# A small chained Pool instruction ahead of every accumulating weight DMA

A Trainium2 kernel in raw Bass, reviewed for correctness before it was run.

## The reference

~~~python
import jax, jax.numpy as jnp
from jax import lax
import numpy as np
D_MODEL = 1024
BATCH = 1
SEQ = 512
DEPTH = 1
DEC_BATCH = 1
DEC_SEQ = 32
PAST_LEN = 256
CHUNK = 64
N_META = 16
D_CONV = D_MODEL
CONV_K = 31
N_HEADS = 16
HEAD_DIM = D_MODEL // N_HEADS
D_ATTN = N_HEADS * HEAD_DIM
D_FF = 4 * D_MODEL
Q_BLOCK = 128
EPS = 1e-6
ATTN_SCALE = HEAD_DIM ** -0.5
OFF_Q = 2 * D_CONV
OFF_K = OFF_Q + D_ATTN
OFF_V = OFF_K + D_ATTN
OFF_G = OFF_V + D_ATTN
D_IN = OFF_G + 2 * D_MODEL
kernel_name = "stickbreak_conformer_hybrid_step"
def _rmsnorm(x, g):
    xf = x.astype(jnp.float32)
    y = xf * lax.rsqrt(jnp.mean(xf * xf, axis=-1, keepdims=True) + EPS)
    return (y * g.astype(jnp.float32)).astype(x.dtype)
def _layernorm(x, g, b):
    xf = x.astype(jnp.float32)
    xc = xf - jnp.mean(xf, axis=-1, keepdims=True)
    var = jnp.mean(xc * xc, axis=-1, keepdims=True)
    y = xc * lax.rsqrt(var + EPS) * g.astype(jnp.float32) + b.astype(jnp.float32)
    return y.astype(x.dtype)
def _in_proj(h, w_in):
    p = h @ w_in
    lead = p.shape[:-1]
    glu = p[..., :D_CONV] * jax.nn.sigmoid(p[..., D_CONV:OFF_Q])
    q = p[..., OFF_Q:OFF_K].reshape(*lead, N_HEADS, HEAD_DIM)
    k = p[..., OFF_K:OFF_V].reshape(*lead, N_HEADS, HEAD_DIM)
    v = p[..., OFF_V:OFF_G].reshape(*lead, N_HEADS, HEAD_DIM)
    return glu, q, k, v, p[..., OFF_G:]
def _conv_branch(ctx, w_dw, b_dw, g_ln, b_ln, w_pw2):
    y = lax.conv_general_dilated(ctx, w_dw[:, None, :].astype(ctx.dtype), window_strides=(1,), padding='VALID',
                                 dimension_numbers=('NWC', 'WIO', 'NWC'), feature_group_count=D_CONV)
    y = y + b_dw
    return jax.nn.silu(_layernorm(y, g_ln, b_ln)) @ w_pw2
def _stick_breaking(q, k, v, q_pos, k_pos):
    z = jnp.einsum('bqhd,bkhd->bhqk', q.astype(jnp.float32), k.astype(jnp.float32)) * ATTN_SCALE
    mask = k_pos[None, :] < q_pos[:, None]
    log_1m = jnp.where(mask, jax.nn.log_sigmoid(-z), 0.0)
    tail = lax.cumsum(log_1m, axis=3, reverse=True) - log_1m
    a = jnp.where(mask, jnp.exp(jax.nn.log_sigmoid(z) + tail), 0.0)
    return jnp.einsum('bhqk,bkhd->bqhd', a, v.astype(jnp.float32)).astype(v.dtype)
def _sb_prompt(q, k, v):
    B, T = q.shape[:2]
    n_blk = -(-T // Q_BLOCK)
    pad = n_blk * Q_BLOCK - T
    q_blocks = jnp.pad(q, ((0, 0), (0, pad), (0, 0), (0, 0)))
    q_blocks = q_blocks.reshape(B, n_blk, Q_BLOCK, N_HEADS, HEAD_DIM).transpose(1, 0, 2, 3, 4)
    k_pos = jnp.arange(T, dtype=jnp.int32)
    starts = jnp.arange(n_blk, dtype=jnp.int32) * Q_BLOCK
    def one_block(args):
        qb, s0 = args
        return _stick_breaking(qb, k, v, s0 + jnp.arange(Q_BLOCK, dtype=jnp.int32), k_pos)
    out = lax.map(one_block, (q_blocks, starts))
    out = out.transpose(1, 0, 2, 3, 4).reshape(B, n_blk * Q_BLOCK, N_HEADS, HEAD_DIM)
    return out[:, :T]
def _merge(conv_out, attn_out, gates, w_out):
    g_conv = jax.nn.sigmoid(gates[..., :D_MODEL])
    g_attn = jax.nn.sigmoid(gates[..., D_MODEL:])
    mixed = g_conv * conv_out + g_attn * attn_out.reshape(*attn_out.shape[:-2], D_ATTN)
    return mixed @ w_out
def _mlp(x, g, w_up, w_down):
    h = _rmsnorm(x, g)
    return jnp.square(jax.nn.relu(h @ w_up)) @ w_down
def _prompt_layer(x, g_mix, w_in, w_dw, b_dw, g_ln, b_ln, w_pw2, w_out, g_mlp, w_up, w_down):
    glu, q, k, v, gates = _in_proj(_rmsnorm(x, g_mix), w_in)
    ctx = jnp.pad(glu, ((0, 0), (CONV_K - 1, 0), (0, 0)))
    conv_out = _conv_branch(ctx, w_dw, b_dw, g_ln, b_ln, w_pw2)
    attn_out = _sb_prompt(q, k, v)
    x = x + _merge(conv_out, attn_out, gates, w_out)
    x = x + _mlp(x, g_mlp, w_up, w_down)
    return x, k, v, glu[:, -(CONV_K - 1):]
def _sample_layer(x, meta_x, cache_k, cache_v, cache_conv,
                  g_mix, w_in, w_dw, b_dw, g_ln, b_ln, w_pw2, w_out, g_mlp, w_up, w_down):
    B, S, _ = x.shape
    P = cache_k.shape[1]
    glu, q, k, v, gates = _in_proj(_rmsnorm(x, g_mix), w_in)
    ctx = jnp.concatenate([cache_conv.astype(glu.dtype), glu], axis=1)
    conv_out = _conv_branch(ctx, w_dw, b_dw, g_ln, b_ln, w_pw2)
    kv_meta = _rmsnorm(meta_x, g_mix) @ w_in[:, OFF_K:OFF_G]
    k_meta = jnp.broadcast_to(kv_meta[:, :D_ATTN].reshape(1, N_META, N_HEADS, HEAD_DIM), (B, N_META, N_HEADS, HEAD_DIM))
    v_meta = jnp.broadcast_to(kv_meta[:, D_ATTN:].reshape(1, N_META, N_HEADS, HEAD_DIM), (B, N_META, N_HEADS, HEAD_DIM))
    k_all = jnp.concatenate([k_meta.astype(k.dtype), cache_k.astype(k.dtype), k], axis=1)
    v_all = jnp.concatenate([v_meta.astype(v.dtype), cache_v.astype(v.dtype), v], axis=1)
    L = N_META + P + S
    q_pos = N_META + P + jnp.arange(S, dtype=jnp.int32)
    attn_out = _stick_breaking(q, k_all, v_all, q_pos, jnp.arange(L, dtype=jnp.int32))
    x = x + _merge(conv_out, attn_out, gates, w_out)
    x = x + _mlp(x, g_mlp, w_up, w_down)
    return x, k, v, ctx[:, -(CONV_K - 1):]
def setup_inputs(seed: int = 0) -> dict:
    key = jax.random.key(seed)
    ks = jax.random.split(key, 20)
    nrm = jax.random.normal
    f32 = jnp.float32
    return {
        "x_prompt": nrm(ks[0], (BATCH, SEQ, D_MODEL), f32),
        "x_sample": nrm(ks[1], (DEC_BATCH, DEC_SEQ, D_MODEL), f32),
        "cache_k": nrm(ks[2], (DEPTH, DEC_BATCH, PAST_LEN, N_HEADS, HEAD_DIM), f32),
        "cache_v": nrm(ks[3], (DEPTH, DEC_BATCH, PAST_LEN, N_HEADS, HEAD_DIM), f32),
        "cache_conv": 0.5 * nrm(ks[4], (DEPTH, DEC_BATCH, CONV_K - 1, D_CONV), f32),
        "meta": nrm(ks[5], (N_META, D_MODEL), f32),
        "g_mix": 1.0 + 0.1 * nrm(ks[6], (DEPTH, D_MODEL), f32),
        "w_in": nrm(ks[7], (DEPTH, D_MODEL, D_IN), f32) * D_MODEL ** -0.5,
        "w_dw": nrm(ks[8], (DEPTH, CONV_K, D_CONV), f32) * CONV_K ** -0.5,
        "b_dw": 0.02 * nrm(ks[9], (DEPTH, D_CONV), f32),
        "g_ln_conv": 1.0 + 0.1 * nrm(ks[10], (DEPTH, D_CONV), f32),
        "b_ln_conv": 0.02 * nrm(ks[11], (DEPTH, D_CONV), f32),
        "w_pw2": nrm(ks[12], (DEPTH, D_CONV, D_MODEL), f32) * D_CONV ** -0.5,
        "w_out": nrm(ks[13], (DEPTH, D_MODEL, D_MODEL), f32) * D_MODEL ** -0.5,
        "g_mlp": 1.0 + 0.1 * nrm(ks[14], (DEPTH, D_MODEL), f32),
        "w_up": nrm(ks[15], (DEPTH, D_MODEL, D_FF), f32) * D_MODEL ** -0.5,
        "w_down": nrm(ks[16], (DEPTH, D_FF, D_MODEL), f32) * D_FF ** -0.5,
        "g_final": 1.0 + 0.1 * nrm(ks[17], (D_MODEL,), f32),
    }
def reference(x_prompt, x_sample, cache_k, cache_v, cache_conv, meta, g_mix, w_in, w_dw, b_dw,
              g_ln_conv, b_ln_conv, w_pw2, w_out, g_mlp, w_up, w_down, g_final):
    assert x_sample.shape[1] <= CHUNK
    B = x_prompt.shape[0]
    meta_p = jnp.broadcast_to(meta.astype(x_prompt.dtype)[None], (B, N_META, D_MODEL))
    xp = jnp.concatenate([meta_p, x_prompt], axis=1)
    xs = x_sample
    meta_x = meta.astype(x_sample.dtype)
    kp, vp, cp, ks_, vs_, cs_ = [], [], [], [], [], []
    for l in range(DEPTH):
        layer_w = (g_mix[l], w_in[l], w_dw[l], b_dw[l], g_ln_conv[l], b_ln_conv[l],
                   w_pw2[l], w_out[l], g_mlp[l], w_up[l], w_down[l])
        xp, k_l, v_l, c_l = _prompt_layer(xp, *layer_w)
        kp.append(k_l); vp.append(v_l); cp.append(c_l)
        xs, k_l, v_l, c_l = _sample_layer(xs, meta_x, cache_k[l], cache_v[l], cache_conv[l], *layer_w)
        ks_.append(k_l); vs_.append(v_l); cs_.append(c_l)
        if l + 1 < DEPTH:
            meta_x = _prompt_layer(meta_x[None], *layer_w)[0][0]
    y_prompt = _rmsnorm(xp, g_final)[:, N_META:]
    y_sample = _rmsnorm(xs, g_final)
    new_k_prompt = jnp.stack(kp)
    new_v_prompt = jnp.stack(vp)
    new_conv_prompt = jnp.stack(cp)
    new_k_sample = jnp.stack(ks_)
    new_v_sample = jnp.stack(vs_)
    new_conv_sample = jnp.stack(cs_)
    return (y_prompt, y_sample, new_k_prompt, new_v_prompt, new_conv_prompt, new_k_sample, new_v_sample, new_conv_sample)
_drawn_inputs = setup_inputs
def setup_inputs(seed=0):
    import zlib
    import numpy as np
    out = dict(_drawn_inputs(seed))
    spreads = {}
    factors = {'b_dw': 4.637, 'b_ln_conv': 8.0}
    for name, (base, spread) in spreads.items():
        noise = np.random.default_rng([zlib.crc32(name.encode()), seed]).standard_normal(out[name].shape)
        drawn = base * np.exp(spread * noise) if base else spread * noise
        out[name] = __import__('jax').numpy.asarray(drawn.astype(out[name].dtype))
    for name, factor in factors.items():
        out[name] = (out[name] * factor).astype(out[name].dtype)
    return out
~~~

## The kernel before

This version passed the check below.

Parts that the change does not touch are left out, as marked.

~~~python
from contextlib import ExitStack
import concourse.bass as bass
from concourse import mybir
P = 128
ACT = mybir.ActivationFunctionType
ALU = mybir.AluOpType
F32 = mybir.dt.float32
F32R = mybir.dt.float32r
BF16 = mybir.dt.bfloat16
D = 1024
KC = D // P
HEADS, HD = 16, 64
META, SEQ, DEC = 16, 512, 32
PAST = 256
TAPS = 31
PAD = TAPS - 1
FF = 4 * D
EPS = 1e-6
TOK = META + SEQ + DEC
OUTTOK = SEQ + DEC
HALF, HALFO = TOK // 2, OUTTOK // 2
KEYS = 5 * P
NEG = -1e30
LOOP_UNITS = 6
N_LOOP = KC * LOOP_UNITS
RING_LOOP, RING = 3, 4
GROUPS_PER_STAGE = KC // 4
ROUNDS = 4
N_GROUPS = (3 + 2 * ROUNDS) * GROUPS_PER_STAGE
T_Q, T_K, T_KC, T_V, T_VT, T_A, T_B, T_G = range(8)
LOOP_TILES = 8
X_TILES = 5
X_EMPTIED = (3, 2)
FIRST_POST = X_TILES + KC * LOOP_TILES + 1
WARM_UP = 16
KT = [(0, 0, 512, 0), (1, 0, 400, 112), (2, 0, 272, 240), (2, 304, 144, 368)]
LAST, N_LAST = (1, 400), META + DEC
S_CACHE0, S_CACHE1, S_OWN = (2, 272), (2, 448), (1, 416)
BANKS = (0, 2, 1)
BANK_COLS = (512, 448, 480)
S_PV = 448
def build(nc, x_prompt, x_sample, cache_k, cache_v, cache_conv, meta, g_mix, w_in, w_dw, b_dw,
          g_ln_conv, b_ln_conv, w_pw2, w_out, g_mlp, w_up, w_down, g_final,
          y_prompt, y_sample, new_k_prompt, new_v_prompt, new_conv_prompt,
          new_k_sample, new_v_sample, new_conv_sample):
    xp, xs = x_prompt[0], x_sample[0]
    def weight(w, name):
        return w.rearrange("(k p) (n c) -> p k n c", p=P, c=P)
    win_v = weight(w_in[0], "in")
    wpw_v = weight(w_pw2[0], "pw2")
    wout_v = weight(w_out[0], "out")
    wup_v = weight(w_up[0], "up")
    wdown_v = w_down[0].rearrange("(r k p) (n c) -> p r k n c", p=P, k=KC, c=P)
    ck_v = cache_k[0, 0].rearrange("(t p) h d -> p t (h d)", p=P).rearrange("p t (n c) -> p t n c", c=P)
    cv_v = cache_v[0, 0].rearrange("(t p) h d -> p t (h d)", p=P).rearrange("p t (n c) -> p t n c", c=P)
    def rows(o):
        return o[0, 0].rearrange("t h d -> t (h d)").rearrange("t (n c) -> t n c", c=P)
    nkp, nvp, nks, nvs = rows(new_k_prompt), rows(new_v_prompt), rows(new_k_sample), rows(new_v_sample)
    ncp = new_conv_prompt[0, 0].rearrange("t (n c) -> t n c", c=P)
    ncs = new_conv_sample[0, 0].rearrange("t (n c) -> t n c", c=P)
    with ExitStack() as ctx:
        def sb(name, shape, dt=F32, where=ctx):
            return where.enter_context(nc.sbuf_tensor(name, shape, dt))
        def sem(name):
            return ctx.enter_context(nc.semaphore(name))
        w_raw = sb("w_raw", [P, RING, KC, P])
        w_hi = sb("w_hi", [P, RING, KC, P], F32R)
        w_lo = sb("w_lo", [P, RING, KC, P], F32R)
        xT = sb("xT", [P, KC, TOK])
        r_hi = sb("r_hi", [P, KC, TOK], F32R)
        r_lo = sb("r_lo", [P, KC, TOK], F32R)
        ident = sb("ident", [P, P])
        ident_b = sb("ident_b", [P, P], BF16)
        ones = sb("ones", [P, P])
        tri = sb("tri", [P, P], F32R)
        negones = sb("negones", [P, P], F32R)
        own_all = sb("own_all", [P, P], F32R)
        own_own = sb("own_own", [P, P], F32R)
        cache_meta = sb("cache_meta", [P, P], F32R)
        neg_diag = sb("neg_diag", [P, P], BF16)
        neg_last = sb("neg_last", [P, N_LAST], BF16)
        cw = sb("cw", [P, KC, PAD + TAPS])
        vecs = sb("vecs", [P, 6 * KC])
        eps_col = sb("eps_col", [P, 1])
        rstd_tok = sb("rstd_tok", [P, 5])
        rstd = sb("rstd", [P, TOK])
        keys = ExitStack()
        k_hi = sb("k_hi", [P, TOK], F32R, where=keys)
        k_lo = sb("k_lo", [P, TOK], F32R, where=keys)
        keys.close()
        n32 = sb("n32", [P, 2, TOK])
        sq = n32[:].rearrange("p a c -> p (a c)")[:, 0:D]
        S1, S2, CC = slice(0, 400), slice(400, 672), slice(672, 704)
        SUMS = 704
        def ring_end(buf):
            return buf[:, RING_LOOP].rearrange("p k c -> p (k c)")[:, 0:SUMS]
        sums, sums_hi, sums_lo = ring_end(w_raw), ring_end(w_hi), ring_end(w_lo)
        def vec(n, k):
            return vecs[:, n * KC + k:n * KC + k + 1]
        G_MIX, B_DW, G_LN, B_LN, G_MLP, G_FINAL = range(6)
        late = ExitStack()
        u_hi = sb("u_hi", [P, KC, OUTTOK], F32R, where=late)
        u_lo = sb("u_lo", [P, KC, OUTTOK], F32R, where=late)
        late.close()
        mid = ExitStack()
        yconv = sb("yconv", [P, KC, OUTTOK], where=mid)
        mixed = sb("mixed", [P, KC, OUTTOK], where=mid)
        sum_y = sb("sum_y", [P, OUTTOK], where=mid)
        loop = ExitStack()
        vT = sb("vT", [P, KEYS], where=loop)
        ck_tok = sb("ck_tok", [P, 2, P], where=loop)
        start = ExitStack()
        x_tok = sb("x_tok", [P, 5, D], where=start)
        cw_rows = sb("cw_rows", [PAD + TAPS, D], where=start)
        vec_rows = sb("vec_rows", [6 * KC, P], where=start)
        mat_f = sb("mat_f", [P, 5, P], where=start)
        diag = sb("diag", [P, 5, P], where=start)
        start.close()
        qT = sb("qT", [P, OUTTOK], where=loop)
        ckT = sb("ckT", [P, 2 * P], where=loop)
        a_sb = sb("a_sb", [P, TOK], where=loop)
        gate_b = sb("gate_b", [P, TOK], where=loop)
        sp = sb("sp", [P, 3, 512], where=loop)
        ez = sb("ez", [P, 3, 512], where=loop)
        sp_hi = sb("sp_hi", [P, 3, 512], F32R, where=loop)
        sp_lo = sb("sp_lo", [P, 3, 512], F32R, where=loop)
        heads2 = (sp, ez)
        kT = sb("kT", [P, KEYS], where=loop)
        v_tok = sb("v_tok", [P, 5, P], where=loop)
        k_tok = sb("k_tok", [P, 5, P], where=loop)
        glu_tok = sb("glu_tok", [92, P], where=loop)
        cv_tok = sb("cv_tok", [P, 2, P], where=loop)
        CTX_CACHE = PAD + META + SEQ
        CTX_S = CTX_CACHE + PAD
        CONV_COLS = CTX_S + DEC - META - PAD
        conv_in = sb("conv_in", [P, CTX_S + DEC], where=loop)
        acc = sb("acc", [P, 2, CONV_COLS], where=loop)
        cw_cur = sb("cw_cur", [P, PAD + TAPS], where=loop)
        bdw_cur = sb("bdw_cur", [P, 1], where=loop)
        gate_a = sb("gate_a", [P, OUTTOK], where=loop)
        q_hi = sb("q_hi", [P, OUTTOK], F32R, where=loop)
        q_lo = sb("q_lo", [P, OUTTOK], F32R, where=loop)
        loop.close()
        post = ExitStack()
        gate_c = sb("gate_c", [P, KC, OUTTOK], where=post)
        part = sb("part", [P, 2, OUTTOK], where=post)
        sum_sq = sb("sum_sq", [P, OUTTOK], where=post)
        rows_back = ExitStack()
        y_tok = sb("y_tok", [P, 5, D], where=rows_back)
        rows_back.close()
        s_hi = sb("s_hi", [P, KC, OUTTOK], F32R, where=post)
        s_lo = sb("s_lo", [P, KC, OUTTOK], F32R, where=post)
        post.close()
        mid.close()
        dense = ctx.enter_context(nc.psum_tensor("dense", [P, 2, 2, 512], F32))
        z = ctx.enter_context(nc.psum_tensor("z", [P, 3, 512], F32))
        pv = ctx.enter_context(nc.psum_tensor("pv", [P, 512], F32))
        x_loaded = [sem(f"x_loaded{t}") for t in range(X_TILES)]
        rows_loaded = sem("rows_loaded")
        raw_loop = [sem(f"raw_loop{n}") for n in range(LOOP_UNITS)]
        raw_post = [sem(f"raw_post{n}") for n in range(4)]
        ck_loaded, cv_loaded = sem("ck_loaded"), sem("cv_loaded")
        hi_done = sem("hi_done")
        lo_done = [sem(f"lo_done{n}") for n in range(RING)]
        tile_done = sem("tile_done")
        emptied = [sem("emptied0"), sem("emptied1")]
        consts, mats = sem("consts"), sem("mats")
        rows_turned, rows_kept = sem("rows_turned"), sem("rows_kept")
        sq_done, root_done, diag_done, spread = (sem(n) for n in ("sq_done", "root_done", "diag_done", "spread"))
        sums_step, sums_done, sumshi_done = sem("sums_step"), sem("sums_done"), sem("sumshi_done")
        eps_set, mean_kept = sem("eps_set"), sem("mean_kept")
        ln_step, rstd_done = sem("ln_step"), sem("rstd_done")
        n32_done, nhi_done, r_ready = sem("n32_done"), sem("nhi_done"), sem("r_ready")
        cur_done = sem("cur_done")
        r_ready_pool, qhi_done, khi_done = sem("r_ready_pool"), sem("qhi_done"), sem("khi_done")
        a_kept, gb_abs, gb_exp, gb_ln, gb_log, gb_done = (sem(n) for n in ("a_kept", "gb_abs", "gb_exp", "gb_ln", "gb_log", "gb_done"))
        ga_abs, ga_exp, ga_ln, ga_log, ga_done = (sem(n) for n in ("ga_abs", "ga_exp", "ga_ln", "ga_log", "ga_done"))
        glu_done, tap_done, y_done = sem("glu_done"), sem("tap_done"), sem("y_done")
        q_kept, ckT_kept, k_kept, v_kept = sem("q_kept"), sem("ckT_kept"), sem("k_kept"), sem("v_kept")
        vtok_kept, ktok_kept, glutok_kept = sem("vtok_kept"), sem("ktok_kept"), sem("glutok_kept")
        z_scored, abs_done, exp_done, log_done = sem("z_scored"), sem("abs_done"), sem("exp_done"), sem("log_done")
        sp_done, sphi_done, splo_done = sem("sp_done"), sem("sphi_done"), sem("splo_done")
        cum_done, prob_done, pv_done = sem("cum_done"), sem("prob_done"), sem("pv_done")
        mix_s_done, mix_done, gates_done = sem("mix_s_done"), sem("mix_done"), sem("gates_done")
        kv_out = sem("kv_out")
        sumy_done, mean_done, centred, ysq_done, ssum_done = (sem(n) for n in ("sumy_done", "mean_done", "centred", "ysq_done", "ssum_done"))
        var_done, u_done, silu_done, s_ready = (sem(n) for n in ("var_done", "u_done", "silu_done", "s_ready"))
        m_done, mhi_done, m_ready = (sem(n) for n in ("m_done", "mhi_done", "m_ready"))
        x2sq_done, x2sum_done, ss2_done = (sem(n) for n in ("x2sq_done", "x2sum_done", "ss2_done"))
        h2_ready, u32_done, uhi_done, u_ready = (sem(n) for n in ("h2_ready", "u32_done", "uhi_done", "u_ready"))
        fin_done = sem("fin_done")
        xg_done, turned, half_kept = sem("xg_done"), sem("turned"), sem("half_kept")
        y_by_dve, y_by_act, y_out = sem("y_by_dve"), sem("y_by_act"), sem("y_out")
        zeroed = sem("zeroed")
        POOL_LOWS = (3, 6)
        def lows_before(k):
            by_pool = sum(c < k for c in POOL_LOWS)
            return k - by_pool, by_pool
        def tile(i, t):
            return X_TILES + LOOP_TILES * i + t
        LOOP_USES = N_LOOP // RING_LOOP
        def lows_of_loop(i, u):
            return 16 * ((LOOP_UNITS // RING_LOOP) * i + u // RING_LOOP + 1)
        def lows_of_post(g, n):
            return 16 * ((LOOP_USES if n < RING_LOOP else 0) + g + 1)
        UNIT_TILE = (T_Q, T_K, T_V, T_A, T_B, T_G)
        def emptied_at(g, n):
            return X_EMPTIED[n % 2] + 2 * g + n // 2 + 1
        def psum2(slot, half):
            return dense[:, slot, :, 0:half]
        def cols2(ap, half):
            return ap.rearrange("p (h c) -> p h c", c=half)
        block = ctx.enter_context(nc.Block())
        @block.sync
        def _(sync):
            for t, dst, src in ((0, x_tok[0:META, 0, :], meta), (0, x_tok[META:P, 0, :], xp[0:P - META]),
                                (1, x_tok[:, 1, :], xp[P - META:2 * P - META]), (2, x_tok[:, 2, :], xp[2 * P - META:3 * P - META]),
                                (3, x_tok[:, 3, :], xp[3 * P - META:4 * P - META]),
                                (4, x_tok[0:META, 4, :], xp[4 * P - META:SEQ]), (4, x_tok[META:META + DEC, 4, :], xs)):
                sync.dma_start(dst, src).then_inc(x_loaded[t], 16)
            for n, v in enumerate((g_mix, b_dw, g_ln_conv, b_ln_conv, g_mlp)):
                sync.dma_start(vec_rows[n * KC:(n + 1) * KC, :], v[0].rearrange("(k p) -> k p", p=P)).then_inc(rows_loaded, 16)
            sync.dma_start(vec_rows[5 * KC:, :], g_final.rearrange("(k p) -> k p", p=P)).then_inc(rows_loaded, 16)
            sync.dma_start(cw_rows[0:PAD, :], cache_conv[0, 0]).then_inc(rows_loaded, 16)
            sync.dma_start(cw_rows[PAD:, :], w_dw[0]).then_inc(rows_loaded, 16)
            BASE = [2 * KC, 3 * KC, 4 * KC, 0, KC, 6 * KC]
            def loads(i, first):
                for u in range(LOOP_UNITS):
                    if not (first and u < RING_LOOP):
                        sync.wait_ge(lo_done[u % RING_LOOP], lows_of_loop(i, u) - 16)
                    sync.dma_start(w_raw[:, u % RING_LOOP], win_v[:, :, bass.ds(BASE[u] + i, 1), :].rearrange("p k n c -> p k (n c)")).then_inc(raw_loop[u], 16)
                    if u == 0:
                        if not first:
                            sync.wait_ge(ckT_kept, i)
                        sync.dma_start(ck_tok[:], ck_v[:, :, bass.ds(i, 1), :].rearrange("p t n c -> p t (n c)")).then_inc(ck_loaded, 16)
                    if u == 5:
                        if not first:
                            sync.wait_ge(pv_done, i)
                        sync.dma_start(cv_tok[:], cv_v[:, :, bass.ds(i, 1), :].rearrange("p t n c -> p t (n c)")).then_inc(cv_loaded, 16)
            loads(0, True)
            with sync.Fori(1, KC) as i:
                loads(i, False)
            for n in range(4):
                if n < RING_LOOP:
                    sync.wait_ge(lo_done[n], 16 * LOOP_USES)
                if n == RING_LOOP:
                    sync.wait_ge(splo_done, 4 * HEADS)
                sync.dma_start(w_raw[:, n], win_v[:, :, 5 * KC + n, :]).then_inc(raw_loop[n] if n < RING_LOOP else raw_post[n], 16)
            def load_group(g, view):
                for n in range(4):
                    sync.wait_ge(lo_done[n], lows_of_post(g, n) - 16)
                    sync.dma_start(w_raw[:, n], view(n)).then_inc(raw_post[n], 16)
            load_group(1, lambda n: win_v[:, :, 5 * KC + 4 + n, :])
            for first_group, view in ((2, wpw_v), (4, wout_v)):
                with sync.Fori(0, 2) as j:
                    load_group(first_group + j, lambda n: view[:, :, bass.ds(4 * j + n, 1), :].rearrange("p k n c -> p k (n c)"))
            with sync.Fori(0, 2) as rr:
                with sync.Fori(0, 4) as j:
                    load_group(6 + 8 * rr + j, lambda n: wup_v[:, :, bass.ds(16 * rr + 4 * j + n, 1), :].rearrange("p k n c -> p k (n c)"))
                for half in range(2):
                    with sync.Fori(0, 2) as j:
                        load_group(10 + 2 * half + 8 * rr + j, lambda n: wdown_v[:, bass.ds(2 * rr + half, 1), :, bass.ds(4 * j + n, 1), :].rearrange("p r k n c -> p (r k) (n c)"))
            for t, done, count in ((0, y_by_dve, 2), (2, y_by_act, 2), (1, y_by_dve, 4), (3, y_by_act, 4)):
                sync.wait_ge(done, count)
                sync.dma_start(y_prompt[0, t * P:(t + 1) * P, :], y_tok[:, t, :]).then_inc(y_out, 16)
            sync.wait_ge(y_by_dve, 5)
            sync.wait_ge(y_by_act, 5)
            sync.dma_start(y_sample[0], y_tok[0:DEC, 4, :]).then_inc(y_out, 16)
            sync.wait_ge(y_out, 16 * 5)
        @block.gpsimd
        def _(pool):
            pool.memset(ident[:], 0.0).then_inc(consts, 1)
            pool.memset(ones[:], 1.0).then_inc(consts, 1)
            pool.memset(neg_diag[:], 0.0).then_inc(consts, 1)
            pool.memset(neg_last[:], 0.0).then_inc(consts, 1)
            pool.memset(mat_f[:], -1.0).then_inc(consts, 1)
            pool.memset(kT[:, TOK + META:KEYS], 0.0).then_inc(zeroed, 1)
            pool.memset(vT[:, TOK + META:KEYS], 0.0).then_inc(zeroed, 1)
            pool.memset(conv_in[:, 0:PAD], 0.0).then_inc(zeroed, 1)
            pool.memset(sum_y[:], 0.0).then_inc(zeroed, 1)
            done = 5
            def select(ap, pattern, base, mult, fill, op=ALU.is_ge):
                nonlocal done
                pool.wait_ge(consts, done)
                pool.affine_select(out=ap, in_=ap, pattern=pattern, compare_op=op, fill=fill, base=base, channel_multiplier=mult).then_inc(consts, 1)
                done += 1
            select(ident[:], [[-1, P]], 0, 1, 1.0, ALU.not_equal)
            select(neg_diag[:], [[1, P]], -1, -1, NEG)
            select(neg_last[:, 0:META], [[1, META]], -1, -1, NEG)
            neg_own = neg_last[:, META:]
            select(neg_own, [[1, DEC]], META - 1, -1, NEG)
            select(neg_own, [[0, DEC]], META + DEC - 1, -1, 0.0)
            select(neg_own, [[0, DEC]], META + DEC + META - 1, -1, NEG)
            select(neg_own, [[0, DEC]], -META, 1, NEG)
            M0 = META + DEC
            select(mat_f[:, 0, :], [[-1, P]], 0, 1, 0.0)
            select(mat_f[:, 2, :], [[0, P]], M0 - 1, -1, 0.0)
            select(mat_f[:, 3, 0:M0], [[-1, M0]], 0, 1, 0.0)
            select(mat_f[:, 3, 0:M0], [[0, M0]], M0 - 1, -1, 0.0)
            select(mat_f[:, 3, M0:P], [[0, P - M0]], M0 - 1, -1, 0.0)
            select(mat_f[:, 3, M0:P], [[1, P - M0]], M0 - 1, -1, -1.0)
            select(mat_f[:, 4, :], [[1, P]], -M0, 0, 0.0)
            pool.wait_ge(consts, done)
            pool.tensor_copy(ident_b[:], ident[:]).then_inc(mats, 1)
            for n, m in enumerate((tri, negones, own_all, own_own, cache_meta)):
                pool.tensor_copy(m[:], mat_f[:, n, :]).then_inc(mats, 1)
            def low(u, s):
                pool.wait_ge(hi_done, u + 1)
                pool.dma_start(w_lo[:, s].bitcast(F32), w_raw[:, s], accum_op=ALU.add).then_inc(lo_done[s], 16)
            low(0, 0)
            low(1, 1)
            for k in POOL_LOWS:
                pool.wait_ge(nhi_done, k + 1)
                pool.tensor_tensor(r_lo[:, k, :], n32[:, k % 2, :], r_hi[:, k, :].bitcast(F32), ALU.subtract).then_inc(r_ready_pool, 1)
            low(2, 2)
            with pool.Fori(1, N_LOOP // RING_LOOP) as j:
                for s in range(RING_LOOP):
                    low(RING_LOOP * j + s, s)
            with pool.Fori(0, N_GROUPS) as g:
                for s in range(RING):
                    low(N_LOOP + RING * g + s, s)
        @block.tensor
        def _(pe):
            def claim(slot, n):
                pe.wait_ge(emptied[slot], n)
            def passes(wslot, slot, m_hi, m_lo, c0, half, k):
                for n, (w, m) in enumerate(((w_hi, m_hi), (w_hi, m_lo), (w_lo, m_hi))):
                    for h in range(2):
                        mm = nc.tensor.matmul(dense[:, slot, h, 0:half], w[:, wslot, k, :], m[:, k, c0 + h * half:c0 + (h + 1) * half],
                                              start=(k == 0 and n == 0), stop=(k == KC - 1 and n == 2))
                return mm
            def dense_unit(wslot, slot, m_hi, m_lo, c0, half, chunk_ready=None):
                for k in range(KC):
                    if chunk_ready is not None:
                        pe.wait_ge(chunk_ready[0], chunk_ready[1] + k)
                    mm = passes(wslot, slot, m_hi, m_lo, c0, half, k)
                mm.then_inc(tile_done, 1)
            pe.wait_ge(consts, 2)
            for _ in range(WARM_UP):
                nc.tensor.matmul(z[:, 0, 0:P], ones[:], ones[:], start=True, stop=True)
            pe.wait_ge(consts, 6)
            for t in range(X_TILES):
                n = P if t < 4 else META + DEC
                pe.wait_ge(x_loaded[t], 32 if t in (0, 4) else 16)
                if t >= 2:
                    claim(t % 2, t // 2)
                for k in range(KC):
                    mm = nc.tensor.transpose(dense[:, t % 2, k // 4, (k % 4) * P:(k % 4) * P + n], x_tok[0:n, t, k * P:(k + 1) * P], ident[0:n, 0:n])
                mm.then_inc(tile_done, 1)
            pe.wait_ge(rows_loaded, 16 * 8)
            for k in range(KC):
                nc.tensor.transpose(z[:, 0, k * 61:(k + 1) * 61], cw_rows[:, k * P:(k + 1) * P], ident[0:61, 0:61])
            nc.tensor.transpose(z[:, 1, 0:6 * KC], vec_rows[:], ident[0:6 * KC, 0:6 * KC]).then_inc(rows_turned, 1)
            for t in range(X_TILES):
                n = P if t < 4 else META + DEC
                pe.wait_ge(diag_done, t + 1)
                dst = z[:, 2, t * P:(t + 1) * P] if t < 4 else pv[:, 0:n]
                mm = nc.tensor.matmul(dst, ones[0:n, :], diag[0:n, t, 0:n], start=(t in (0, 4)), stop=True, skip_group_check=True)
            mm.then_inc(spread, 1)
            pe.wait_ge(rows_kept, 2)
            for _ in range(WARM_UP):
                nc.tensor.matmul(z[:, 0, 0:P], ones[:], ones[:], start=True, stop=True)
            pe.wait_ge(mats, 6)
            def scores(i, hh, first=False):
                r = slice(hh * HD, (hh + 1) * HD)
                if hh == 0:
                    pe.wait_ge(ckT_kept, i + 1)
                    pe.wait_ge(q_kept, i + 1)
                    pe.wait_ge(k_kept, i + 1)
                def score(bank, off, keys, q0, q1, start=False):
                    return nc.tensor.matmul(z[:, bank, off:off + q1 - q0], keys, qT[r, q0:q1], start=start, stop=False, skip_group_check=True)
                def score_split(bank, off, j, q0, start=False):
                    for n, (kp, qp) in enumerate(((k_hi, q_hi), (k_hi, q_lo), (k_lo, q_hi))):
                        nc.tensor.matmul(z[:, bank, off:off + SEQ - q0], kp[r, j * P:(j + 1) * P], qp[r, q0:SEQ], start=(start and n == 0), stop=False, skip_group_check=True)
                def mask(bank, off, m):
                    return nc.tensor.matmul(z[:, bank, off:off + m.shape[1]], ident_b[:], m, start=False, stop=False, skip_group_check=True)
                score(*S_CACHE0, ckT[r, 0:P], SEQ, OUTTOK, start=True)
                score(*S_CACHE1, ckT[r, P:2 * P], SEQ, OUTTOK)
                score_split(0, 0, 0, 0, start=True)
                mask(0, 0, neg_diag[:, META:P]).then_inc(z_scored, 1)
                for j in (2, 3):
                    bank, off, _, q0 = KT[j]
                    score_split(bank, off, j, q0)
                    mm = mask(bank, off, neg_diag[:])
                mm.then_inc(z_scored, 1)
                if hh == 0 and not first:
                    pe.wait_ge(mix_s_done, i)
                bank, off, _, q0 = KT[1]
                score_split(bank, off, 1, q0, start=True)
                mask(bank, off, neg_diag[:])
                score(*LAST, kT[r, 4 * P:5 * P], SEQ - META, OUTTOK)
                mask(*LAST, neg_last[:]).then_inc(z_scored, 1)
            def cumulate(head):
                pe.wait_ge(splo_done, 4 * head + 4)
                def add(m, dst, n, parts, src):
                    for part_ in parts:
                        mm = nc.tensor.matmul(z[:, dst[0], dst[1]:dst[1] + n], m[:], part_[src], start=False, stop=False, skip_group_check=True)
                    return mm
                def own(m, dst, n, src):
                    return add(m, dst, n, (sp_hi, sp_lo), (slice(None), src[0], slice(src[1], src[1] + n)))
                def summed(m, dst, n, src):
                    return add(m, dst, n, (sums_hi, sums_lo), (slice(None), src))
                n1, n2, n3 = (KT[j][2] for j in (1, 2, 3))
                own(tri, (0, 0), SEQ, (0, 0))
                own(tri, (2, 0), BANK_COLS[2], (2, 0))
                own(tri, (1, 0), n1, (1, 0))
                own(own_own, LAST, N_LAST, LAST)
                own(negones, (2, n2 - n3), n3 + DEC, KT[3][0:2])
                for cache in (S_CACHE0, S_CACHE1):
                    own(own_all, (2, cache[1] - META), N_LAST, LAST)
                summed(negones, (0, SEQ - n1), n1, S1)
                summed(negones, (1, n1 - n2), n2, S2)
                summed(cache_meta, S_OWN, DEC, CC).then_inc(cum_done, 1)
            def values(i, first=False):
                both = [(slice(hh * HD, (hh + 1) * HD), heads2[hh]) for hh in range(2)]
                pe.wait_ge(vtok_kept, i + 1)
                pe.wait_ge(cv_loaded, 16 * (i + 1))
                if not first:
                    pe.wait_ge(mix_done, i)
                pe.wait_ge(prob_done, 3 * (2 * i + 1) + 3)
                for n, (bank, off, cols, q0) in enumerate(KT):
                    for r, prob in both:
                        nc.tensor.matmul(pv[r, q0:SEQ], v_tok[:, n, r], prob[:, bank, off:off + cols], start=(n == 0), stop=False, skip_group_check=True)
                for r, prob in both:
                    nc.tensor.matmul(pv[r, SEQ - META:SEQ], v_tok[:, 4, r], prob[:, LAST[0], LAST[1]:LAST[1] + META], start=False, stop=True, skip_group_check=True)
# ... lines 426 to 521 left out
            for h in range(2):
                mm = nc.tensor.matmul(z[:, h, 0:HALFO], ones[:], sum_y[:, h * HALFO:(h + 1) * HALFO], start=True, stop=True)
            mm.then_inc(mean_done, 1)
            for f in (4, 5):
                gate_conv(f)
            pe.wait_ge(ssum_done, KC)
            for h in range(2):
                mm = nc.tensor.matmul(z[:, h, 0:HALFO], ones[:], sum_sq[:, h * HALFO:(h + 1) * HALFO], start=True, stop=True)
            mm.then_inc(var_done, 1)
            for f in (6, 7):
# ... lines 532 to 539 left out
            for h in range(2):
                mm = nc.tensor.matmul(z[:, h, 0:HALFO], ones[:], n32[:, 1, h * HALFO:(h + 1) * HALFO], start=True, stop=True)
            mm.then_inc(ss2_done, 1)
            for n in range(1, 4):
# ... lines 544 to 575 left out
            for t in range(5):
                n = P if t < 4 else DEC
                mm = nc.tensor.matmul(dense[0:n, 1, 0, t:t + 1], n32[:, 1, t * P:t * P + n], ones[:, 0:1], start=(t == 0), stop=True, skip_group_check=True)
            mm.then_inc(ss2_done, 1)
        @block.scalar
        def _(act):
# ... lines 582 to 596 left out
            LAST_TOK = META + DEC
# ... lines 598 to 790 left out
            def up(g, f, n, half):
                U = 2 * KC * ((g0 - 6) // 8) + f
# ... lines 793 to 843 left out
        def _(dve):
# ... lines 845 to 874 left out
            normalise()
            dve.wait_ge(zeroed, 4)
            def conv(i, taps):
                for k in taps:
# ... lines 879 to 881 left out
                    else:
                        dve.wait_ge(tap_done, TAPS * i + k - 1)
                        nc.vector.scalar_tensor_tensor(dst, src, w, dst, ALU.mult, ALU.add).then_inc(tap_done, 1)
            def gate_mix(i):
                mixed_cur = mixed[:, bass.ds(i, 1), :].rearrange("p n c -> p (n c)")
# ... lines 887 to 893 left out
            def conv_end(i):
                y_cur = yconv[:, bass.ds(i, 1), :].rearrange("p n c -> p (n c)")
                dve.wait_ge(tap_done, TAPS * (i + 1))
                nc.vector.scalar_tensor_tensor(y_cur[:, 0:SEQ], acc[:, 0, 0:SEQ], bdw_cur[:, 0:1], acc[:, 1, 0:SEQ], ALU.add, ALU.add)
                nc.vector.scalar_tensor_tensor(y_cur[:, SEQ:], acc[:, 0, CONV_COLS - DEC:], bdw_cur[:, 0:1], acc[:, 1, CONV_COLS - DEC:], ALU.add, ALU.add).then_inc(y_done, 1)
                dve.wait_ge(y_done, i + 1)
                nc.vector.tensor_tensor(sum_y[:], sum_y[:], y_cur, ALU.add).then_inc(sumy_done, 1)
            CONV = [range(a, b) for a, b in ((0, 8), (8, 11), (11, 12), (12, 13), (13, 16), (16, 24), (24, 27), (27, 28), (28, 29), (29, TAPS))]
            def turn(i, prev=None):
# ... lines 903 to 906 left out
                def softplus_sum(head, n, hh):
                    sp = heads2[hh]
                    b, c = BANKS[n], BANK_COLS[BANKS[n]]
                    dve.wait_ge(log_done, 3 * head + n + 1)
                    nc.vector.scalar_tensor_tensor(sp[:, b, 0:c], z[:, b, 0:c], 0.0, sp[:, b, 0:c], ALU.max, ALU.add).then_inc(sp_done, 1)
                def softplus_low(head, n, hh):
                    sp = heads2[hh]
# ... lines 914 to 918 left out
                def tile_sums(head, hh):
                    sp = heads2[hh]
                    dve.wait_ge(sp_done, 3 * head + 3)
                    nc.vector.tensor_copy(sums[:, S2.start:S2.start + n2 - n3], sp[:, 2, 0:n2 - n3])
                    nc.vector.tensor_tensor(sums[:, S2.stop - n3:S2.stop], sp[:, 2, n2 - n3:n2], sp[:, 2, o3:o3 + n3], ALU.add)
                    nc.vector.tensor_tensor(sums[:, CC], sp[:, 2, S_CACHE0[1]:S_CACHE0[1] + DEC], sp[:, 2, S_CACHE1[1]:S_CACHE1[1] + DEC], ALU.add)
                    nc.vector.tensor_copy(sums[:, 0:n1 - n2], sp[:, 1, 0:n1 - n2]).then_inc(sums_step, 1)
                    dve.wait_ge(sums_step, 2 * head + 1)
                    last = sums[:, S2.stop - META:S2.stop]
                    nc.vector.tensor_tensor(last, last, sp[:, 1, LAST[1]:LAST[1] + META], ALU.add).then_inc(sums_step, 1)
                    dve.wait_ge(sums_step, 2 * head + 2)
                    nc.vector.tensor_tensor(sums[:, n1 - n2:n1], sp[:, 1, n1 - n2:n1], sums[:, S2], ALU.add).then_inc(sums_done, 1)
                def sums_low(head):
                    dve.wait_ge(sumshi_done, head + 1)
# ... lines 933 to 994 left out
            for k in range(KC + 1):
                if k < KC:
                    nc.vector.tensor_tensor(yconv[:, k, :], yconv[:, k, :], rstd[:, 0:OUTTOK], ALU.subtract).then_inc(centred, 1)
                if k >= 1:
                    dve.wait_ge(ysq_done, k)
                    if k >= 2:
                        dve.wait_ge(ssum_done, k - 1)
                    nc.vector.tensor_tensor(sum_sq[:], sum_sq[:], part[:, (k - 1) % 2, :], ALU.add).then_inc(ssum_done, 1)
            dve.wait_ge(rstd_done, 2)
            for k in range(KC + 1):
# ... lines 1005 to 1009 left out
            with dve.Fori(2, 4) as g:
                for n in range(4):
# ... lines 1012 to 1019 left out
                    dve.wait_ge(emptied[n % 2], emptied_at(g, n))
                    nc.vector.tensor_tensor(n32[:, n % 2, 0:OUTTOK], part[:, n % 2, :], mixed[:, fs, :].rearrange(flat), ALU.add).then_inc(m_done, 1)
                    dve.wait_ge(mhi_done, f + 1)
                    nc.vector.tensor_tensor(r_lo[:, fs, 0:OUTTOK].rearrange(flat), n32[:, n % 2, 0:OUTTOK], r_hi[:, fs, 0:OUTTOK].rearrange(flat).bitcast(F32), ALU.subtract)\
                        .then_inc(m_ready, 1)
            def residual(tile_n, slot, x_cur):
                dve.wait_ge(tile_done, tile_n)
                nc.vector.tensor_tensor(cols2(x_cur, HALFO), psum2(slot, HALFO), cols2(x_cur, HALFO), ALU.add).then_inc(emptied[slot], 1)
            def add_square(count):
                dve.wait_ge(x2sq_done, count)
                nc.vector.tensor_tensor(n32[:, 1, 0:OUTTOK], n32[:, 1, 0:OUTTOK], n32[:, 0, 0:OUTTOK], ALU.add).then_inc(x2sum_done, 1)
            dve.wait_ge(m_ready, KC)
            nc.vector.memset(n32[:, 1, :], 0.0).then_inc(mean_kept, 1)
# ... lines 1033 to 1043 left out
            def up(g, g0, n, half):
                f = 4 * (g - g0) + n
                U = 2 * KC * ((g0 - 6) // 8) + f
# ... lines 1047 to 1084 left out
_INS = ["x_prompt", "x_sample", "cache_k", "cache_v", "cache_conv", "meta", "g_mix", "w_in", "w_dw", "b_dw",
        "g_ln_conv", "b_ln_conv", "w_pw2", "w_out", "g_mlp", "w_up", "w_down", "g_final"]
_OUTS = [(1, SEQ, D), (1, DEC, D), (1, 1, META + SEQ, HEADS, HD), (1, 1, META + SEQ, HEADS, HD), (1, 1, PAD, D),
         (1, 1, DEC, HEADS, HD), (1, 1, DEC, HEADS, HD), (1, 1, PAD, D)]
def kernel(**inputs):
# ... lines 1090 to 1094 left out
    for name in _INS:
        a = _np.ascontiguousarray(inputs[name])
        arrays[f"in_{name}_dram"] = a
        args.append(nc.dram_tensor(f"in_{name}_dram", a.shape, mybir.dt.from_np(a.dtype), kind="ExternalInput").ap())
    for n, shape in enumerate(_OUTS):
        args.append(nc.dram_tensor(f"out_{n}_dram", shape, F32, kind="ExternalOutput").ap())
# ... lines 1101 to 1104 left out
~~~

## The change

Each low-part step on the Pool queue now runs a one-column `tensor_tensor` between its wait on `hi_done` and the accumulating DMA that forms `w_lo`. The instruction adds two columns of `ones` into a new scratch tile `tick` and raises a new semaphore `ticked`. Each step first waits for the previous step's tick, so the small instructions run strictly one after another. The arithmetic of the kernel stays as it was.

~~~diff
--- before.py
+++ after.py
@@ -81,8 +81,9 @@
         neg_last = sb("neg_last", [P, N_LAST], BF16)
         cw = sb("cw", [P, KC, PAD + TAPS])
         vecs = sb("vecs", [P, 6 * KC])
         eps_col = sb("eps_col", [P, 1])
+        tick = sb("tick", [P, 1])
         rstd_tok = sb("rstd_tok", [P, 5])
         rstd = sb("rstd", [P, TOK])
         keys = ExitStack()
         k_hi = sb("k_hi", [P, TOK], F32R, where=keys)
@@ -190,9 +191,9 @@
         h2_ready, u32_done, uhi_done, u_ready = (sem(n) for n in ("h2_ready", "u32_done", "uhi_done", "u_ready"))
         fin_done = sem("fin_done")
         xg_done, turned, half_kept = sem("xg_done"), sem("turned"), sem("half_kept")
         y_by_dve, y_by_act, y_out = sem("y_by_dve"), sem("y_by_act"), sem("y_out")
-        zeroed = sem("zeroed")
+        zeroed, ticked = sem("zeroed"), sem("ticked")
         POOL_LOWS = (3, 6)
         def lows_before(k):
             by_pool = sum(c < k for c in POOL_LOWS)
             return k - by_pool, by_pool
@@ -277,8 +278,9 @@
             pool.memset(kT[:, TOK + META:KEYS], 0.0).then_inc(zeroed, 1)
             pool.memset(vT[:, TOK + META:KEYS], 0.0).then_inc(zeroed, 1)
             pool.memset(conv_in[:, 0:PAD], 0.0).then_inc(zeroed, 1)
             pool.memset(sum_y[:], 0.0).then_inc(zeroed, 1)
+            pool.memset(tick[:], 0.0).then_inc(ticked, 1)
             done = 5
             def select(ap, pattern, base, mult, fill, op=ALU.is_ge):
                 nonlocal done
                 pool.wait_ge(consts, done)
@@ -305,8 +307,10 @@
             for n, m in enumerate((tri, negones, own_all, own_own, cache_meta)):
                 pool.tensor_copy(m[:], mat_f[:, n, :]).then_inc(mats, 1)
             def low(u, s):
                 pool.wait_ge(hi_done, u + 1)
+                pool.wait_ge(ticked, u + 1)
+                pool.tensor_tensor(tick[:], ones[:, 0:1], ones[:, 0:1], ALU.add).then_inc(ticked, 1)
                 pool.dma_start(w_lo[:, s].bitcast(F32), w_raw[:, s], accum_op=ALU.add).then_inc(lo_done[s], 16)
             low(0, 0)
             low(1, 1)
             for k in POOL_LOWS:
~~~

## The check

The check is the build for the chip, then a run in the instruction-level simulator with its race detector on. The run must end, and the outputs must be finite and agree with the reference within bounds. The ways it can end:

A. it passes
B. a data race: two accesses to the same memory (SBUF, PSUM or DRAM) that nothing orders, a PSUM bank conflict among them
C. a semaphore race: a wait that different increments can meet, or an increment or clear that is not ordered with a wait and can change what the wait sees
D. deadlock or hang: instructions wait on each other for ever, whether the build finds the cycle, the simulator stops, or the run times out
E. NaN or inf turns up in an output or on the way
F. wrong values: finite, but they differ from the reference by more than the check allows
G. a read of memory that was never written or still holds another tile's data, or an access out of bounds
H. the build refuses the kernel: no space, an operand or instruction that the hardware rules do not allow, or a check of the builder such as low-precision accumulation
I. the chip stops the program with an error

## The review, before the run

**The `ticked` count.** `pool.memset(tick[:], 0.0).then_inc(ticked, 1)` brings the semaphore to 1. Step `u` waits for `u + 1` and then adds 1, so this holds only if `u` takes every value once, in order.
- The prologue calls `low(0, 0)`, `low(1, 1)` and `low(2, 2)`.
- The first loop has `N_LOOP // RING_LOOP` = 48 // 3 = 16 as its bound and starts at 1. `RING_LOOP * j + s` therefore covers 3 to 47.
- The second loop has `N_GROUPS` = (3 + 8) * 2 = 22 groups of 4, and `N_LOOP + RING * g + s` covers 48 to 135.

There is no gap and no repeat. Step 135 waits for 136, and the 135 earlier ticks plus the memset give exactly 136. The final value is 137. The two `POOL_LOWS` instructions between steps 1 and 2 do not touch `ticked`.

**Deadlock.** The new wait depends only on earlier Pool instructions, which wait on nothing that comes later. `hi_done` is still waited on first, with the same value. No other engine waits on `ticked`, so no cross-engine cycle is added.

**Semaphore race.** Only Pool raises `ticked`, and each increment is waited for before the next is issued. This is the same chain that `consts` uses in `select`. The last increment has no waiter. No data depends on it.

**Races on `tick`.** The writers are the memset and 136 `tensor_tensor` instructions. Each write is separated from the previous one by `pool.wait_ge(ticked, u + 1)`. The Trainium skill's GPSIMD Engine Reference says consecutive Pool instructions are no barrier between the cores, and here a completion semaphore orders each pair. Nothing reads `tick`.

**Read of `ones`.** It is written by `pool.memset(ones[:], 1.0).then_inc(consts, 1)`, one of five increments. The first `select` waits for `consts` at 5 on the same queue, well before `low(0, 0)`, so the read is initialised and ordered. The tensor engine's reads of `ones` are read against read. No shown line writes it again, and it is allocated in `ctx` before every aliased stack, so nothing aliases it.

**SBUF space and aliasing.** This place deserves the least trust, since the layout is nearly full.
- The permanent part through `n32`, without `tick`, is about 115,992 bytes per partition.
- `mid` adds 36,992 bytes, reaching 152,984.
- `loop` ends near 211,888 and `post` near 211,736.

The SBUF page of the Trainium skill gives about 208 KiB usable, or about 212,800 bytes, so about 900 remain. `tick` costs 4 bytes, or 32 with padding, and padding on the other odd sizes is under 150. It fits.

`tick` is allocated before every aliased stack, so `keys`/`n32`, `late`/`mid` and `start`/`loop` move together. `kT` still begins 32,256 bytes after `x_tok`, beyond the 30,208 bytes of `start`, so the early memset of `kT` remains clear of the start-up tiles.

**Legality.** `pool.tensor_tensor(out, in0, in1, op)` already appears for `r_lo`. All operands are `[P, 1]` float32 in SBUF, start at partition 0, and none is in PSUM. About 111 semaphores are allocated against the 256 on the core, of which some are reserved. The second register-valued wait uses the same expression as the `hi_done` wait.

**The DMA and its consumers.** `w_raw`, `w_lo` and `lo_done[s]` keep their slots, order and counts of 16. The extra instruction only delays the DMA. The loads of `w_raw` still wait on `lo_done`, so a later low part cannot be overtaken. Added delay removes no ordering edge.

**Numerics.** `tick` holds 2.0 and feeds nothing, so no output changes.

Chances: A 94%, B 1%, C 1%, D 1%, E 0.3%, F 0.7%, G 0.5%, H 1.2%, I 0.3%.

Forecast: A

## The result

The version passed the check. It also gave the right result on a Trainium2 chip.

## An earlier try

An earlier version of this change failed with a data race:

~~~text
RaceCondition: Single-core race (core 0)
READ(tick) without proper synchronization with prior op WRITE(tick) which is Pool instruction #36, but this READ is only synchronized with Pool instructions through #29.
Prior Instruction I-549 :  PL TensorTensor wait:S[hi_done]>=1 out=[dt.float32@tick_set:[[1, 128], [1, 1]]] in=[dt.float32@tick_set:[[1, 128], [1, 1]], dt.float32@tick_set:[[1, 128], [1, 1]]] op=AluOpType.add 
Current Instruction I-552 :  PL TensorTensor wait:S[hi_done]>=2 out=[dt.float32@tick_set:[[1, 128], [1, 1]]] in=[dt.float32@tick_set:[[1, 128], [1, 1]], dt.float32@tick_set:[[1, 128], [1, 1]]] op=AluOpType.add 
~~~

From that version to this one:

~~~diff
--- before.py
+++ after.py
@@ -302,19 +302,20 @@
             select(mat_f[:, 3, M0:P], [[0, P - M0]], M0 - 1, -1, 0.0)
             select(mat_f[:, 3, M0:P], [[1, P - M0]], M0 - 1, -1, -1.0)
             select(mat_f[:, 4, :], [[1, P]], -M0, 0, 0.0)
             pool.wait_ge(consts, done)
             pool.tensor_copy(ident_b[:], ident[:]).then_inc(mats, 1)
             for n, m in enumerate((tri, negones, own_all, own_own, cache_meta)):
                 pool.tensor_copy(m[:], mat_f[:, n, :]).then_inc(mats, 1)
             def low(u, s):
                 pool.wait_ge(hi_done, u + 1)
-                pool.tensor_tensor(tick[:], tick[:], tick[:], ALU.add)
+                pool.wait_ge(ticked, u + 1)
+                pool.tensor_tensor(tick[:], ones[:, 0:1], ones[:, 0:1], ALU.add).then_inc(ticked, 1)
                 pool.dma_start(w_lo[:, s].bitcast(F32), w_raw[:, s], accum_op=ALU.add).then_inc(lo_done[s], 16)
             low(0, 0)
             low(1, 1)
             for k in POOL_LOWS:
                 pool.wait_ge(nhi_done, k + 1)
                 pool.tensor_tensor(r_lo[:, k, :], n32[:, k % 2, :], r_hi[:, k, :].bitcast(F32), ALU.subtract).then_inc(r_ready_pool, 1)
             low(2, 2)
             with pool.Fori(1, N_LOOP // RING_LOOP) as j:
                 for s in range(RING_LOOP):
~~~

## Which parts matter

Each of these was run through the same check:

- the change without its part at lines 281 to 281 (from `done = 5`) of the kernel before: deadlocked ("DeadlockException: Deadlock detected! / simulate(): machine quiescent with 55 timeline(s) still parked — deadlock: /   core 0 I-4489: parked on SemWait { wait: SyncWait { sync_type: semaphore, id: 141, ant_name: Some("n32_done"), wait_mode: sem_ge_imm, wait_value: Some(6), wait_reg: None }, receive_overhead_ns: 8 }")
- the change without its part at lines 309 to 309 (from `pool.dma_start(w_lo[:, s].bitcast(F32), w_raw[:, s], accum_op=ALU.add)`) of the kernel before: passed the check

## Why

The riskiest place is the scratch tile `tick`, which every low-part step on the Pool queue rewrites. The chain on `ticked` orders those writes. `pool.memset(tick[:], 0.0).then_inc(ticked, 1)` brings the semaphore to 1. Step `u` passes `pool.wait_ge(ticked, u + 1)`, writes `tick`, and adds 1 on completion. The wait of step `u` is therefore met only when the memset and all `u` earlier ticks have completed.

The count is exact. The prologue takes `u` = 0, 1, 2. The first loop runs `j` from 1 to 15 and gives 3 to 47. The second runs 22 groups of 4 and gives 48 to 135. The last wait asks for 136, which is the memset plus 135 ticks.

The earlier try shows what lacking this order costs. It ran `pool.tensor_tensor(tick[:], tick[:], tick[:], ALU.add)` with no wait on `ticked` and no increment. The detector named two such instructions, one waiting for `hi_done` at 1 and one at 2, so `low(0, 0)` and `low(1, 1)`. Program order on one queue did not satisfy it: the second read was "only synchronized with Pool instructions through #29", while the write was #36.

Those numbers can be placed in the code. Between the last `select` and the first tick stand the copy to `ident_b` and five copies to the matrices. Counting back seven from #36 gives the last `select`, which is what `pool.wait_ge(consts, done)` had waited for. Nothing later on the queue had been waited for in a way that covered the tick. The same count explains why the report did not name the memset of `tick`, which stands before the selects.

The cure changed two things at once: the wait and increment were added, and the inputs became `ones[:, 0:1]`. The wait with its increment orders the read and write that the detector named. Whether the new inputs alone would have passed, leaving only write after write on one queue, was not run.

The new read of `ones` is ordered too. Its memset is one of the five increments of `consts` that the first `select` waits for, earlier on the same queue.

The memset is also the seed of the count. With it left out, the check deadlocked. In Pool's code order, `low(0, 0)` then waits for `ticked` at 1, and the only remaining increments stand after that wait, on the same tick and later ones. Pool stays there and never reaches its `POOL_LOWS` work, which comes after `low(1, 1)`. The message names a waiter for `n32_done` at 6. If `n32_done` rises once a chunk, the sixth chunk takes the half of `n32` that Pool's step for chunk 3 still has to read, so that waiter is probably downstream of Pool; the lines that would prove it are left out.

With the wait and the tick left out and the memset kept, the check passed. The accumulating DMA does not need the tick for its correctness: its own wait on `hi_done` and its increments of `lo_done[s]` are unchanged.

No shown line reads `tick` in this version, so its value of 2.0 reaches no output. The build accepted the extra four bytes per partition and the extra semaphore.

The evidence does not settle what the tick is good for, nor whether it costs or saves time.

## On a chip

This version also gave the right result on a Trainium2 chip, so a simulator pass is not the only support here. One right run does not cover every timing of the Pool cores and the DMAs; what covers the ticks is the semaphore chain in the code. The speed of the extra Pool instruction, which by the skill's GPSIMD page shares its SBUF interfaces with the Vector engine, is shown by nothing.

## The review in hindsight

The forecast was right. The deciding step was the count of `ticked` over all trips, with the memset as the first increment, joined to "Each write is separated from the previous one by `pool.wait_ge(ticked, u + 1)`". The earlier try failed for want of a wait between one tick and the next, and the run without the memset shows that the initial 1 is needed.

One ranking found no support in the runs. The review gave the least trust to the SBUF layout, while both failing runs shown concern the tick's ordering and its seed. The layout arithmetic was still worth doing, since it left about 900 bytes.

## What to carry to other kernels

When a repeated instruction on one engine other than the tensor engine rewrites a scratch tile, look for a wait on a completion semaphore or an explicit drain between the trips. The earlier try shows that program order on the Pool queue does not satisfy the race detector when one trip reads what the trip before it wrote. When each trip waits for a count that the trip before it raises, find the increment that starts the chain and count every trip through prologue and loops: without the seeding memset this kernel deadlocked. The waiter that a deadlock message prints need not be at the missing increment, so follow the queue order back to the first wait that nothing can meet.
